# A change to a kernel

A Trainium2 kernel in raw Bass. Each change is traced through the code before it is run; then its result is given, and at the end why.

## The inputs

From the reference program:

~~~python
D_MODEL = 1024
BATCH = 1
SEQ = 512
DEPTH = 1
HEAD_DIM = 64
N_HEADS = 8
N_KV_HEADS = 2
GROUP = N_HEADS // N_KV_HEADS
WINDOW = 128
BLOCK = 128
ATTN_SCALE = HEAD_DIM ** -0.5
ATTN_WIDTH = N_HEADS * HEAD_DIM
KV_WIDTH = N_KV_HEADS * HEAD_DIM
CONV_GROUPS = 8
CONV_WIDTH = CONV_GROUPS * 64
CONV_K = 3
IN_WIDTH = ATTN_WIDTH + 2 * KV_WIDTH + 3 * CONV_WIDTH + 2 * D_MODEL
D_FF = 2816
FFN_CONV_K = 3
NORM_EPS = 1e-5
DEPTH_2 = 2
CHUNK = 64
MIX_WIDTH = D_MODEL
ATT_HEADS = 8
ATT_HEAD_DIM = 64
ATT_WIDTH = ATT_HEADS * ATT_HEAD_DIM
LEFT_CHUNKS = 8
BAND = (LEFT_CHUNKS + 1) * CHUNK
REL_CLIP = 256
RET_HEADS = 4
RET_HEAD_DIM = 128
RET_WIDTH = RET_HEADS * RET_HEAD_DIM
SPLIT_WIDTHS = (ATT_WIDTH, ATT_WIDTH, ATT_WIDTH, ATT_WIDTH,
                RET_WIDTH, RET_WIDTH, RET_WIDTH, RET_WIDTH)
IN_WIDTH_2 = sum(SPLIT_WIDTHS)
EPS = 1e-6
ROPE_BASE = 10000.0
NEG_INF = -1e30
_drawn_inputs = setup_inputs
def setup_inputs(seed=0):
    out = dict(first_inputs(seed))
    for name, value in second_inputs(seed + 1).items():
        if name != "x":
            out[name + "_2"] = value
    return out
def setup_inputs(seed=0):
    import zlib
    import numpy as np
    out = dict(_drawn_inputs(seed))
    spreads = {}
    factors = {'sinks': 7.599, 'ffn_norm': 2.922, 'rel_bias_2': 8.0, 'final_gain_2': 2.867}
    for name, (base, spread) in spreads.items():
        noise = np.random.default_rng([zlib.crc32(name.encode()), seed]).standard_normal(out[name].shape)
        drawn = base * np.exp(spread * noise) if base else spread * noise
        out[name] = __import__('jax').numpy.asarray(drawn.astype(out[name].dtype))
    for name, factor in factors.items():
        out[name] = (out[name] * factor).astype(out[name].dtype)
    return out
~~~

## The kernel

This version passes the check below. Parts that the changes do not touch are left out, as marked.

~~~python
from contextlib import ExitStack
import numpy as np
import concourse.bass as bass
from concourse import mybir
ACT = mybir.ActivationFunctionType
ALU = mybir.AluOpType
F32 = mybir.dt.float32
F32R = mybir.dt.float32r
I32 = mybir.dt.int32
AX = mybir.AxisListType
MASKED = -1e30
ROUND = float(1.5 * 2 ** 23)
WH, WL, Z = 0, 3072, 6144
XH, XL = Z, Z + 4096
QA, QB, K1A, K1B, K2, VV = Z + 8192, Z + 10240, Z + 12288, Z + 12800, Z + 13312, Z + 13824
P1H, P1L = Z + 14848, Z + 15872
MH, ML = Z + 8192, Z + 12288
AH, AL, CH, CL = Z + 16896, Z + 18944, Z + 20992, Z + 23040
GH, GL = Z + 8192, Z + 16384
AV, RVH, RVL = Z + 8192, Z + 12288, Z + 14336
YRH, YRL = AV, AV + 2048
QK = Z + 16384
P2H, P2L = Z + 21504, Z + 23168
YAH, YAL = Z + 24832, Z + 26880
R_COLS = Z + 28928
RAW, H = 0, 3072
ID = 7168
PV = 7296
PV_BIN, PV_CW, PV_FC, PV_G1, PV_G2, PV_GF, PV_GN, PV_SINK, PV_INV = 0, 34, 46, 178, 186, 194, 202, 218, 226
PV_COLS = 227
SMALL = PV + PV_COLS
COS, SIN = 7680, 8192
RB, ACC, T0 = 8704, 9216, 9728
Y = 11264
F_COLS = Y + 6760
XIN, JUNK = Y, Y + 4096
MASK, S1, P1, VF, CC, U1, CV = (Y, Y + 256, Y + 1280, Y + 3328, Y + 3840, Y + 4352, Y + 4864)
TA, TC = S1, S1 + 1024
CG, CVV, TH, TR = Y, Y + 1024, Y + 2048, Y + 2560
SB, PB, DT, HK, SG, OB, RO = (Y, Y + 1280, Y + 2560, Y + 3584, Y + 4608, Y + 5632, Y + 6144)
PARTS = [list(range(0, 8)), list(range(8, 16)), list(range(16, 22))]
RET_SLOTS = ((17, 18), (19, 20), (21, 22), (23, 24))
SLOTS = ["q1", "k1", "g0", "g1", "q2", "k2", "v4", "v5", "g2", "q3", "k3", "g3", "q4", "k4", "v6",
         "v7", "q5", "k5", "g4", "q6", "k6", "q7", "k7", "g5", "g6", "g7"]
def tall(w, c0, nk=8, k0=0):
    return [(w, [(128 * (k0 + k), 128)], c0, 128) for k in range(nk)]
def wide(w, ks, cols):
    return [(w, [(128 * k, 128)], c, 128) for k in ks for c in cols]
def qcols(ks, ts):
    out = []
    for k in ks:
        for t in ts:
            out.append(("w_in", [(128 * k, 128)], 64 * t, 64))
            out.append(("w_in", [(128 * k, 128)], 64 * (4 + t), 64))
    return out
def attn_rows(c0):
    return [("w_attn_branch", [(64 * t, 64), (64 * (4 + t), 64)], c0, 128) for t in range(4)]
def item_col(i, what):
    if i < 4:
        return {"q": 0, "k": 512, "g": 1536}[what] + 128 * i
    return {"q": 2048, "k": 2560, "g": 3584}[what] + 128 * (i - 4)
def plan():
# ... lines 63 to 89 left out
    for l in range(2):
# ... lines 91 to 93 left out
        u.append((f"{l}q0", tall(wi, item_col(0, "q"))))
        u.append((f"{l}k0", tall(wi, item_col(0, "k"))))
        for s in SLOTS:
            i = int(s[1])
# ... lines 98 to 112 left out
class Queues:
    def __init__(self):
        self.q = {e: [] for e in ("sync", "scalar", "vector", "gpsimd", "tensor")}
        self.count = {}
        self.at = {}
    def put(self, engine, name, after, fn, sem=None, step=1):
        if name is not None:
            sem = sem or engine
            self.count[sem] = self.count.get(sem, 0) + step
            assert name not in self.at, name
            self.at[name] = (sem, self.count[sem])
        for w in after:
            assert w in self.at, (name, w)
        self.q[engine].append((name, [self.at[w] for w in after], fn, sem, step))
    def A(self, name, after, fn):
        self.put("scalar", name, after, fn)
    def V(self, name, after, fn):
        self.put("vector", name, after, fn)
    def G(self, name, after, fn):
        self.put("gpsimd", name, after, fn)
    def T(self, name, after, fn):
        self.put("tensor", name, after, fn)
    def dma(self, name, after, out, src, sem, engine="sync"):
        self.put(engine, name, after, lambda e: e.dma_start(out, src), sem=sem, step=16)
    def emit(self, engine, e, sems):
        waited = {}
        for name, waits, fn, sem, step in self.q[engine]:
            for s, v in waits:
                if waited.get(s, 0) < v:
                    e.wait_ge(sems[s], v)
                    waited[s] = v
            inst = fn(e)
            if name is not None:
                inst.then_inc(sems[sem], step)
def two_blocks_kernel(nc, w_units, consts, dmat, x, pvec, positions, rel, gain, out, stop=None):
# ... lines 148 to 151 left out
    NU = len(keys)
    ctx = ExitStack()
    with ctx:
        RA = ctx.enter_context(nc.sbuf_tensor("RA", [128, R_COLS], F32R))
        FA = ctx.enter_context(nc.sbuf_tensor("FA", [128, F_COLS], F32))
        PS = [ctx.enter_context(nc.psum_tensor(f"ps{i}", [128, 512], F32)) for i in range(8)]
        Q = Queues()
        A, V, G, T, dma = Q.A, Q.V, Q.G, Q.T, Q.dma
        def R(c, n=512, p0=0, p1=128):
            return RA[p0:p1, c:c + n]
        def Rf(c, n=512, p0=0, p1=128):
            return RA[p0:p1, c:c + n].bitcast(F32)
        def F(c, n=512, p0=0, p1=128):
            return FA[p0:p1, c:c + n]
        def steps(ap, dims):
            return bass.AP(ap.tensor, ap.offset, [list(ap.ap[0])] + dims)
        def bank(b, n=512, c=0, p0=0, p1=128):
            return PS[b][p0:p1, c:c + n]
        small_next = [SMALL]
        def columns(n):
            c = small_next[0]
            small_next[0] += n
            assert small_next[0] <= COS
            return c
        def copy(dst, src):
            return lambda eng: eng.activation(dst, src, ACT.Copy)
        def func(dst, src, f, scale=1.0, bias=0.0, accum=None):
            if accum is None:
                return lambda eng: eng.activation(dst, src, f, bias=bias, scale=scale)
            return lambda eng: eng.activation(dst, src, f, bias=bias, scale=scale, accum_out=accum)
        def tt(dst, a, b, op):
            return lambda eng: eng.tensor_tensor(dst, a, b, op)
        def sub(dst, a, b):
            return tt(dst, a, b, ALU.subtract)
        def mul(dst, a, b):
            return tt(dst, a, b, ALU.mult)
        def add(dst, a, b):
            return tt(dst, a, b, ALU.add)
        def stt(dst, a, s, b, op0, op1):
            return lambda eng: eng.scalar_tensor_tensor(dst, a, s, b, op0=op0, op1=op1)
        def ts(dst, src, s1, op0, s2=None, op1=None):
            if s2 is None:
                return lambda e: e.tensor_scalar(dst, src, s1, None, op0=op0)
            return lambda e: e.tensor_scalar(dst, src, s1, s2, op0=op0, op1=op1)
        def recip(dst, src):
            return lambda e: e.reciprocal(dst, src)
        def mmul(dst, a, b, start, stop_):
            return lambda e: e.matmul(dst, a, b, start=start, stop=stop_)
        freed, held = {}, set()
        def take(x):
            assert x not in held, x
            held.add(x)
            return freed.pop(x, [])
        def free(x, *names):
            held.discard(x)
            freed[x] = list(names)
        def in_step(chains):
            chains = [c for c in chains if c is not None]
            while chains:
                chains = [c for c in chains if next(c, 0) is None]
        def staggered(chains):
            chains = list(chains)
            for n in range(len(chains) + 1):
                if n < len(chains):
                    next(chains[n], 0)
                if n:
                    in_step([chains[n - 1]])
        later = []
        def catch_up(n):
            in_step([later.pop(0)() for _ in range(min(n, len(later)))])
        midway = []
        def at_half():
            jobs = midway[:]
            del midway[:]
            for job in jobs:
                job()
# ... lines 228 to 234 left out
        def load_to(u):
            while issued[0] <= min(u, NU - 1):
                v = issued[0]
                n = widths[v]
                dma(f"raw.{v}", [f"wl.{v - 3}"] if v >= 3 else [], F(RAW + 1024 * (v % 3), n),
                    w_units[v][:, 0:n], f"raw{v % 3}")
                issued[0] += 1
# ... lines 242 to 258 left out
        def unit(key):
            u = index[key]
            prepare_to(u + 2)
            return u
        def mm3(o, sh, sl, mh, ml, start, stop_, after=(), name=None):
            T(None, after, mmul(o, sh, mh, start, False))
            T(None, [], mmul(o, sh, ml, False, False))
            T(name, [], mmul(o, sl, mh, False, stop_))
        def gemm_tall(key, b, xh, xl, nk=8, xafter=None):
            u = unit(key)
            h, l = w_slot[u]
            for k in range(nk):
                after = [f"wl.{u}"] + take(f"bank{b}") if k == 0 else []
                if xafter is not None:
                    after = after + xafter(k)
                mm3(bank(b), R(h + 128 * k, 128), R(l + 128 * k, 128), R(xh(k)), R(xl(k)),
                    k == 0, k == nk - 1, after, f"gemm.{key}" if k == nk - 1 else None)
                if k == nk // 2 - 1:
                    at_half()
        def gemm_pair(keys_, banks, xh, xl, nk=8, xafter=None):
            us = [unit(keys_[0]), index[keys_[1]]]
            for k in range(nk):
                for key, u, b in zip(keys_, us, banks):
                    h, l = w_slot[u]
                    after = [f"wl.{u}"] + take(f"bank{b}") if k == 0 else []
                    if xafter is not None:
                        after = after + xafter(k)
                    mm3(bank(b), R(h + 128 * k, 128), R(l + 128 * k, 128), R(xh(k)), R(xl(k)),
                        k == 0, k == nk - 1, after, f"gemm.{key}" if k == nk - 1 else None)
                at_half()
# ... lines 289 to 304 left out
        def token_major(key, ks, places, colw, first, last, xafter=None):
            u = unit(key)
            hw, lw = w_slot[u]
            n = 0
            for i, k in enumerate(ks):
                for t in range(4):
                    b, c = places[t]
# ... lines 312 to 321 left out
                    sh, sl = R(XH + 512 * k + 128 * t, 128), R(XL + 512 * k + 128 * t, 128)
                    T(None, after, mmul(o, sh, mh, st, False))
                    T(None, [], mmul(o, sh, ml, False, False))
                    T(fin, [], mmul(o, sl, mh, False, sp))
                    n += 1
                if i == len(ks) // 2 - 1:
                    at_half()
        ring = [0]
        def next_bank(banks):
            b = banks[ring[0] % len(banks)]
            ring[0] += 1
            return b
        tr = [0]
        def t_slot():
            s = tr[0] % 3
            tr[0] += 1
            return T0 + 512 * s, f"t{s}"
        def turn_squares(tag, src, b, after):
            for t in range(4):
                T(f"{tag}.sT" if t == 3 else None, after + ["ident"] + take(f"bank{b}") if t == 0 else [],
                  lambda e, t=t: e.transpose(bank(b, 128, 128 * t), F(src + 128 * t, 128), F(ID, 128)))
        def sum_squares(tag, b, dst):
            V(f"{tag}.ss", [f"{tag}.sT"], lambda e: e.tensor_reduce(
                F(dst, 4), bank(b).rearrange("p (t f) -> p t f", t=4), AX.X, ALU.add))
            free(f"bank{b}", f"{tag}.ss")
        def col_rstd(tag, ms, dst, tmp, after, n=4):
            A(f"{tag}.s", after, func(F(tmp, n), F(ms, n), ACT.Sqrt))
            V(f"{tag}.r", [f"{tag}.s"], recip(F(dst, n), F(tmp, n)))
            V(f"{tag}.t", [f"{tag}.r"], mul(F(tmp, n), F(ms, n), F(dst, n)))
            V(f"{tag}.u", [f"{tag}.t"], stt(F(tmp, n), F(tmp, n), -0.5, F(dst, n), ALU.mult, ALU.mult))
            V(tag, [f"{tag}.u"], stt(F(dst, n), F(tmp, n), 1.5, F(dst, n), ALU.add, ALU.mult))
        def bit_rstd(tag, ss, ms, dst, tmp, after, scale, eps, E=G):
# ... lines 354 to 365 left out
                    V(f"{tag}.u{n}", [f"{tag}.t{n}"], stt(t, t, -0.5, y, ALU.mult, ALU.mult))
                    V(last, [f"{tag}.u{n}"], stt(y, t, 1.5, y, ALU.add, ALU.mult))
                else:
                    G(f"{tag}.u{n}", [f"{tag}.t{n}"], mul(t, t, y))
                    G(f"{tag}.v{n}", [f"{tag}.u{n}"], ts(t, t, -0.5, ALU.mult, 1.5, ALU.add))
                    G(last, [f"{tag}.v{n}"], mul(y, t, y))
                prev = last
        def spread(tag, col, b, after):
            for t in range(4):
                T(tag if t == 3 else None, after + ["ident"] + take(f"bank{b}") if t == 0 else [],
                  lambda e, t=t: e.transpose(bank(b, 128, 128 * t), F(col + t, 1).to_broadcast([128, 128]),
                                             F(ID, 128)))
        def finish():
            with nc.Block() as block:
                sems = {s: ctx.enter_context(nc.semaphore(f"s_{s}")) for s in Q.count}
                @block.sync
                def _(e):
                    Q.emit("sync", e, sems)
                    for s in sorted(Q.count):
                        if s.startswith("out") or stop:
                            e.wait_ge(sems[s], Q.count[s])
                @block.scalar
                def _(e):
                    Q.emit("scalar", e, sems)
                @block.vector
                def _(e):
                    Q.emit("vector", e, sems)
                @block.gpsimd
                def _(e):
                    Q.emit("gpsimd", e, sems)
                @block.tensor
                def _(e):
                    Q.emit("tensor", e, sems)
        dma("ident", [], F(ID, 128), consts[0], "c0")
        x_cols = x[0].rearrange("(t p) c -> p t c", t=4)
        def load_x(j):
            dma(f"x.{j}", [], steps(F(XIN + 256 * j, 256), [[1024, 4], [1, 256]]),
                x_cols[:, :, 256 * j:256 * j + 256], f"x{j}")
        load_x(0)
        dma("pvec", [], F(PV, PV_COLS), pvec, "c1")
        load_to(0)
        load_x(1)
        load_to(1)
        load_x(2)
        load_x(3)
        load_to(2)
        HB, NSINK, SS, MS, RC, TMP = columns(16), columns(8), columns(4), columns(4), columns(4), columns(4)
        SQ = columns(8)
        V("one", [], lambda e: e.memset(F(TMP, 4), 1.0))
        A("table", ["one"], func(F(RC, 4), F(TMP, 4), ACT.Exp))
        xh = lambda k: XH + 512 * k
        xl = lambda k: XL + 512 * k
        xt_bank = lambda k: (0, 5, 6, 7)[k % 4]
        def turn_x(k):
            for t in range(4):
                b = xt_bank(k)
                T(f"xT.{k}" if t == 3 else None, [f"x.{k // 2}", "ident"] + take(f"bank{b}") if t == 0 else [],
                  lambda e, t=t, b=b: e.transpose(bank(b, 128, 128 * t), F(XIN + 1024 * t + 128 * k, 128), F(ID, 128)))
        def first_operand(k):
            b, gain = xt_bank(k), F(PV + PV_G1 + k, 1)
            A(f"xh.{k}", [f"xT.{k}", "pvec"], func(R(xh(k)), bank(b), ACT.Copy, scale=gain))
            yield
            V(f"xl.{k}", [f"xh.{k}"], stt(R(xl(k)), bank(b), gain, Rf(xh(k)), ALU.mult, ALU.subtract))
        def keep_x(k):
            b = xt_bank(k)
            (V if k < 4 else A)(f"h0.{k}", [f"xl.{k}"], (lambda e: e.tensor_copy(F(H + 512 * k), bank(b))) if k < 4 else copy(F(H + 512 * k), bank(b)))
            free(f"bank{b}", f"h0.{k}")
        def square_x(half):
            for t in range(4):
                A(f"ss.{half}.{t}", [f"x.{2 * half}", f"x.{2 * half + 1}"] + [f"ss.0.{t}"] * half, func(
                    F(JUNK + 512 * t, 512), F(XIN + 1024 * t + 512 * half, 512), ACT.Square, accum=F(SQ + 4 * half + t, 1)))
# ... lines 437 to 445 left out
        V("hb", ["pvec"], ts(F(HB, 16), F(PV + PV_BIN + 18, 16), 0.5, ALU.mult))
        def stacked_q(key, b, qa, qb, after, bias=None, scale=1.0, src=None):
            of = (lambda p: bank(b, 512, 0, p, p + 64)) if src is None else (lambda p: F(src[0], 512, p, p + 64))
            for n, (q, p) in enumerate(((qa, 0), (qb, 64))):
                f = ACT.Copy if bias is None else ACT.Identity
                bb = 0.0 if bias is None else F(bias, 1, p, p + 64)
                A(f"{key}.h{n}", after, func(R(q, 512, p, p + 64), of(p), f, scale=scale, bias=bb))
            yield
            for n, (q, p) in enumerate(((qa, 0), (qb, 64))):
                dst, hi = R(q, 512, 64 - p, 128 - p), Rf(q, 512, p, p + 64)
                if bias is None:
                    fn = stt(dst, of(p), scale, hi, ALU.mult, ALU.subtract)
                else:
                    fn = stt(dst, of(p), F(bias, 1, p, p + 64), hi, ALU.add, ALU.subtract)
                V(f"{key}.l{n}", [f"{key}.h1"], fn)
            free(f"bank{b}" if src is None else src[1], f"{key}.l1")
        def stacked_k(key, b, k1a, k1b, k2, after, bias=None):
            n = 0
            for k1, p in ((k1a, 0), (k1b, 64)):
                for d in (p, 64 - p):
                    src = bank(b, 512, 0, p, p + 64)
                    f = ACT.Copy if bias is None else ACT.Identity
                    bb = 0.0 if bias is None else F(bias, 1, p, p + 64)
                    A(f"{key}.h{n}", after, func(R(k1, 512, d, d + 64), src, f, bias=bb))
                    n += 1
            yield
            for n, (k1, p) in enumerate(((k1a, 0), (k1b, 64))):
                src = bank(b, 512, 0, p, p + 64)
                dst, hi = R(k2, 512, p, p + 64), Rf(k1, 512, p, p + 64)
                if bias is None:
                    fn = sub(dst, src, hi)
                else:
                    fn = stt(dst, src, F(bias, 1, p, p + 64), hi, ALU.add, ALU.subtract)
                V(f"{key}.l{n}", [f"{key}.h3"], fn)
            free(f"bank{b}", f"{key}.l1")
        def stacked_scores(o, q, k1, k2, head, i, k0, nk, after, name):
            p = 64 * head
            T(None, after, mmul(o, R(q + 128 * i, 128), R(k1 + k0, nk), True, False))
            T(name, [], mmul(o, R(q + 128 * i, 128, p, p + 64), R(k2 + k0, nk, p, p + 64), False, True))
        def stacked_v(key, b, dst, after):
            src = bank(b).rearrange("p (h d) -> p h d", h=8)
            d = lambda c: steps(R(dst + c, 64), [[128, 8], [1, 64]])
            return src, d(0), d(64)
        def normalise(tag, k, gain_col, ready, read, engine=V):
            t, tn = t_slot()
            V(f"{tag}.f{k}", [ready] + take(tn), stt(F(t), F(H + 512 * k), F(gain_col + k, 1), F(RB), ALU.mult, ALU.mult))
            A(f"{tag}.h{k}", [f"{tag}.f{k}", read], copy(R(xh(k)), F(t)))
            yield
            engine(f"{tag}.l{k}", [f"{tag}.h{k}"], sub(R(xl(k)), F(t), Rf(xh(k))))
            free(tn, f"{tag}.l{k}")
        NORMALISED = ([], [0, 1], [2, 3], [4, 5, 6, 7])
        qb = [1, 2, 3, 4]
        bin_ = PV + PV_BIN
        for g in range(4):
            gemm_wide(f"q.w{g}", [2 * g, 2 * g + 1], qb, xh, xl, g == 0, g == 3, lambda k: [f"xl.{k}"])
# ... lines 501 to 508 left out
                def spread_rstd():
                    spread("rb", RC, 0, ["rc"])
                    A("rn", ["rb"], copy(F(RB), bank(0)))
                    free("bank0", "rn")
                midway.append(spread_rstd)
            if g == 1:
                for k in range(5, 8):
                    keep_x(k)
            staggered(normalise("x0", k, PV + PV_G1, "rn", f"gemm.q.w{k // 2}", (V, G)[k % 2]) for k in NORMALISED[g])
        dma("mask", ["ss.1.3", "xT.7"], F(MASK, 256), consts[1:3].rearrange("a p q -> p a q"), "c2")
        gemm_tall("k", 5, xh, xl, 8, lambda k: [f"x0.l{k}"])
        def q_evacuate(m):
            t, tn = t_slot()
            V(f"qn.{m}", ["gemm.q.w3"] + take(tn), mul(F(t), bank(qb[m]), F(RB)))
            free(f"bank{qb[m]}", f"qn.{m}")
            yield from stacked_q(f"q{m}", qb[m], QA + 512 * m, QB + 512 * m, [f"qn.{m}"], bin_ + m, src=(t, tn))
        k_split = stacked_k("k", 5, K1A, K1B, K2, ["gemm.k"], bin_ + 4)
        staggered([q_evacuate(0), q_evacuate(1), k_split, q_evacuate(2), q_evacuate(3)])
        gemm_tall("v", 6, xh, xl)
        A("vf", ["gemm.v"], func(F(VF), bank(6), ACT.Identity, bias=F(bin_ + 5, 1)))
        free("bank6", "vf")
        stages = [(n, g) for n in range(4) for g in range(2)]
        DEN, ND, RD, SE = columns(8), columns(8), columns(8), columns(8)
        small = lambda base, s, n=4: F(base + 4 * (s % 2), n)
        def a_scores(s):
            n, g = stages[s]
            k0 = 128 * max(n - 1, 0)
            nk = 128 * (n + 1) - k0
            for t in range(4):
                b = 4 + t // 2
                after = take(f"bank{b}") if t % 2 == 0 else []
                if s == 0:
                    after = after + ["k.l1", "q3.l1"]
                stacked_scores(bank(b, nk, 256 * (t % 2)), (QA, QB)[g] + 512 * t, (K1A, K1B)[g], K2, g, n,
                               k0, nk, after, f"S.{s}.{t}")
        def a_softmax(s):
            n, g = stages[s]
            nk = 256 if n else 128
            mc = MASK if n else MASK + 128
            pb = P1 + 1024 * (s % 2)
            for t in range(4):
                b = 4 + t // 2
                head = 4 * g + t
                after = [f"S.{s}.{2 * (t // 2) + 1}", "mask"] + take(f"s1.{t}")
                V(f"m.{s}.{t}", after, lambda e, t=t, b=b, head=head: e.tensor_tensor_reduce(
                    F(S1 + 256 * t, nk), bank(b, nk, 256 * (t % 2)), F(mc, nk), -0.125,
                    F(NSINK + head, 1), ALU.add, ALU.min, small(ND + t, s, 1)))
                if t % 2:
                    free(f"bank{b}", f"m.{s}.{t}")
                A(f"e.{s}.{t}", [f"m.{s}.{t}"] + take(f"p1.{s % 2}.{t}"), func(
                    F(pb + 256 * t, nk), F(S1 + 256 * t, nk), ACT.Exp, scale=-1.0,
                    bias=small(ND + t, s, 1), accum=small(DEN + t, s, 1)))
                free(f"s1.{t}", f"e.{s}.{t}")
            V(f"sm.{s}", [f"m.{s}.3"], add(small(SE, s), F(PV + PV_SINK + 4 * g, 4), small(ND, s)))
            A(f"se.{s}", [f"sm.{s}"], func(small(SE, s), small(SE, s), ACT.Exp))
            yield
            V(f"dn.{s}", [f"se.{s}"], add(small(RD, s), small(SE, s), small(DEN, s)))
            V(f"rd.{s}", [f"dn.{s}"], recip(small(RD, s), small(RD, s)))
            for t in range(4):
                G(f"pn.{s}.{t}", [f"rd.{s}"], ts(F(pb + 256 * t, nk), F(pb + 256 * t, nk),
                                                 small(RD + t, s, 1), ALU.mult))
        def a_transpose(s):
            n, g = stages[s]
            pb = P1 + 1024 * (s % 2)
            for j in range(2 if n else 1):
                b = 6 + j
                for t in range(4):
                    after = [f"pn.{s}.3"] + take(f"bank{b}") if t == 0 else []
                    T(f"pT.{s}.{j}" if t == 3 else None, after, lambda e, t=t, j=j, b=b: e.transpose(
                        bank(b, 128, 128 * t), F(pb + 256 * t + 128 * j, 128), F(ID, 128)))
            for t in range(4):
                free(f"p1.{s % 2}.{t}", f"pT.{s}.{1 if n else 0}")
        def a_split(s):
            n, g = stages[s]
            blocks = range(2 if n else 1)
            for j in blocks:
                A(f"pTh.{s}.{j}", [f"pT.{s}.{j}"] + take(f"pt1.{j}"), copy(R(P1H + 512 * j), bank(6 + j)))
            yield
            for j in blocks:
                V(f"pTl.{s}.{j}", [f"pTh.{s}.{j}"], sub(R(P1L + 512 * j), bank(6 + j), Rf(P1H + 512 * j)))
                free(f"bank{6 + j}", f"pTl.{s}.{j}")
        def a_values(s):
            n, g = stages[s]
            nb = 2 if n else 1
            for j in range(nb):
                kb = n - nb + 1 + j
                after = [f"pTl.{s}.{j}"]
                if j == 0:
                    after = after + take("bank3") + (["vl"] if s == 0 else [])
                v = R(VV + 256 * kb + 128 * g, 128)
                T(None, after, mmul(bank(3), v, R(P1H + 512 * j), j == 0, False))
                T(f"at.{s}" if j == nb - 1 else None, [], mmul(bank(3), v, R(P1L + 512 * j), False, j == nb - 1))
            for j in range(nb):
                free(f"pt1.{j}", f"at.{s}")
        def both_halves(tag, after, head, dst):
            p, o = 64 * head, 64 - 64 * head
            A(f"{tag}.o", after, func(F(dst, 512, p, p + 64), bank(3, 512, 0, o, o + 64), ACT.Copy))
            yield
            V(tag, [f"{tag}.o"], add(F(dst, 512, p, p + 64), F(dst, 512, p, p + 64), bank(3, 512, 0, p, p + 64)))
            free("bank3", tag)
        def a_finish(s):
            n, g = stages[s]
            p0, p1 = 64 * g, 64 * g + 64
            t, tn = t_slot()
            yield from both_halves(f"as.{s}", [f"at.{s}"] + take(tn), g, t)
            d = lambda c: steps(R(c + 128 * n, 128, p0, p1), [[512, 4], [1, 128]])
            src = F(t, 512, p0, p1).rearrange("p (t q) -> p t q", t=4)
            A(f"ah.{s}", [f"as.{s}"], copy(d(AH), src))
            yield
            V(f"al.{s}", [f"ah.{s}"], sub(d(AL), src, d(AH).bitcast(F32)))
            free(tn, f"al.{s}")
# ... lines 620 to 726 left out
        def squares(tag, m, after, acc, engine=V):
            if m == 0:
                A(f"{tag}q.0", after + take(tag), func(F(acc), F(H), ACT.Square))
                return
            t, tn = t_slot()
            A(f"{tag}q.{m}", after + take(tn), func(F(t), F(H + 512 * m), ACT.Square))
            engine(f"{tag}a.{m}", [f"{tag}q.{m}", f"{tag}q.0"] + ([f"{tag}a.{m - 1}"] if m > 1 else []),
                   add(F(acc), F(acc), F(t)))
            free(tn, f"{tag}a.{m}")
        def residual(done, b, m, gain_col, tag, xread):
            V(f"{tag}h.{m}", [done], stt(F(H + 512 * m), bank(b), 0.5, F(H + 512 * m), ALU.mult, ALU.add))
            free(f"bank{b}", f"{tag}h.{m}")
            squares(tag, m, [f"{tag}h.{m}"], ACC, G)
            gain = F(PV + gain_col + m, 1)
            A(f"{tag}g.{m}", [f"{tag}h.{m}", xread], func(R(xh(m)), F(H + 512 * m), ACT.Copy, scale=gain))
            yield
            V(f"{tag}l.{m}", [f"{tag}g.{m}"], stt(R(xl(m)), F(H + 512 * m), gain, Rf(xh(m)), ALU.mult, ALU.subtract))
        mh = lambda k: MH + 512 * k
        ml = lambda k: ML + 512 * k
        def project(tag, banks, xh, xl, nk, xafter, job):
            gemm_pair([f"{tag}0", f"{tag}1"], banks[:2], xh, xl, nk, xafter)
            later.append(lambda: job(0, banks[0]))
            later.append(lambda: job(1, banks[1]))
            for m in range(2, 8):
                gemm_tall(f"{tag}{m}", banks[m], xh, xl, nk)
                later.append(lambda m=m: job(m, banks[m]))
                catch_up(2)
# ... lines 754 to 757 left out
        act_of = lambda j: j if j < 16 else j - 16
        def ffn_half(j, w, b, done, first=False):
            cb = (CG, CVV)[w] + 512 * (j % 2)
            nm = "gv"[w]
# ... lines 762 to 775 left out
        def ffn_act(j):
# ... lines 777 to 787 left out
            free(f"cg{j % 2}", f"acl.{j}")
        def half_job(j, w, b, done, first=False):
            yield from ffn_half(j, w, b, done, first)
            if w:
                yield from ffn_act(j)
# ... lines 793 to 810 left out
        def up_pair(j):
            for w, nm in ((0, "ug"), (1, "uv")):
                b = next_bank(B8)
                gemm_tall(f"{nm}{j}", b, xh, xl, 8, (lambda k: [f"x2.l{k}"]) if j == 2 else None)
                later.append(lambda b=b, w=w, nm=nm: half_job(j, w, b, f"gemm.{nm}{j}"))
                catch_up(2 if w == 0 and j % 2 == 0 and len(later) > 1 else 1)
# ... lines 817 to 819 left out
        gi = [0]
        def g_step(fn):
            prev = f"tr.{gi[0]}" if gi[0] else "tr.p"
            gi[0] += 1
            G(f"tr.{gi[0]}", [prev], fn)
# ... lines 825 to 846 left out
        TWO_PI = 6.2831845
        def trig():
            A("cos", [trig_ready], func(F(COS), prod, ACT.Sin, scale=TWO_PI))
            A("sin.a", [trig_ready], func(F(SIN, 512, 0, 64), F(t_d, 512, 0, 64), ACT.Sin, scale=TWO_PI))
            A("sin", ["sin.a"], func(F(SIN, 512, 64, 128), F(t_d, 512, 64, 128), ACT.Sin, scale=-TWO_PI))
        gh = lambda j: GH + 512 * act_of(j)
        gl = lambda j: GL + 512 * act_of(j)
        def down(part, m, b):
            V(f"d{part}h.{m}", [f"gemm.d{part}.{m}"], stt(F(H + 512 * m), bank(b), 0.5, F(H + 512 * m), ALU.mult, ALU.add))
            free(f"bank{b}", f"d{part}h.{m}")
# ... lines 857 to 877 left out
        def final_1(m, b):
# ... lines 879 to 887 left out
            else:
                G(f"f1a.{m}", [f"f1q.{m}", "f2a.0"] + ([f"f1a.{m - 1}"] if m > 1 else []), add(F(ACC), F(ACC), F(t)))
                V(f"f2a.{m}", [f"f1q.{m}", f"f2a.{m - 1}"], stt(F(SG), F(t), F(GF2 + m, 1), F(SG), ALU.mult, ALU.add))
                free(tn, f"f1a.{m}", f"f2a.{m}")
            V(f"fl.{m}", [f"fg.{m}"], stt(R(xl(m)), F(H + 512 * m), gain, Rf(xh(m)), ALU.mult, ALU.subtract))
        free("f1", "n2.sT")
        project("d2.", [next_bank(B8) for _ in range(8)], lambda k: gh(16 + k), lambda k: gl(16 + k), 6,
                lambda k: [f"acl.{16 + k}"], final_1)
        if stop == "block1":
            return finish()
        NM, DE, RD2 = columns(4), columns(4), columns(4)
        SS2, MS2, RC2, R12, TMP2 = columns(4), columns(4), columns(4), columns(4), columns(4)
        hoff = {3: 0, 0: 512, 2: 640, 1: 1024}
        eps = 1e-6
        for i in range(4):
            G(f"fill.{i}", ["acl.21", "sin"], lambda e, i=i: e.memset(
                F(SB + hoff[i] + 128 * i + 64, 64, 0, 64), -MASKED))
        for l in range(2):
            pre = str(l)
            gcol = GG if l == 0 else PV + PV_GN + 8
            xready = (lambda k: [f"fl.{k}"]) if l == 0 else (lambda k: [f"n3l.{k}"])
            rcol = R12 if l == 0 else RC
            for g in range(4):
                token_major(f"{l}v{g}", [2 * g, 2 * g + 1], [(t, 0) for t in range(4)], 512,
                            g == 0, g == 3, xready)
                if g == 0 and l == 0:
                    turn_squares("f1", ACC, 4, ["f1a.7"])
                    free("f1", "f1.sT")
                    turn_squares("f2", SG, 5, ["f2a.7"])
                    sum_squares("f1", 4, SS)
# ... lines 918 to 945 left out
                            G(f"x1.{k}", ["r1", f"z.{k}"], mul(hk, hk, F(OB)))
            if l == 0:
                free("ob", "x1.7")
            normed = lambda k: [f"{pre}x.l{k}"]
            gemm_tall(f"{l}q0", 6, xh, xl, 8, normed)
            for t in range(4):
                src, dh, dl = stacked_v("av", t, AV + 1024 * t, [])
                rc = F(rcol + t, 1)
                A(f"{pre}avh.{t}", [f"gemm.{l}v3", f"{pre}rcol"], func(dh, src, ACT.Copy, scale=rc))
                V(f"{pre}avl.{t}", [f"{pre}avh.{t}"], stt(dl, src, rc, dh.bitcast(F32), ALU.mult, ALU.subtract))
                free(f"bank{t}", f"{pre}avl.{t}")
            def item_cols(i):
                base = QK + 2560 * (i % 2)
                return [base + 512 * n for n in range(5)]
            def evac_qk(i, w, b, key):
                cols = item_cols(i)
                after = [f"gemm.{key}"]
                room = take(f"qk{i % 2}{w}")
                if i < 4:
                    if w == "q":
                        yield from stacked_q(key, b, cols[0], cols[1], after + room, scale=0.125)
                    else:
                        yield from stacked_k(key, b, cols[2], cols[3], cols[4], after + room)
                    return
                h, lo = cols[0:2] if w == "q" else cols[2:4]
                t, tn = t_slot()
                t2, tn2 = t_slot()
                V(f"{key}.a", after + ["cos"] + take(tn), mul(F(t), bank(b), F(COS)))
                V(f"{key}.b", ["sin"] + take(tn2), mul(F(t2, 512, 64, 128), bank(b, 512, 0, 0, 64), F(SIN, 512, 0, 64)))
                V(f"{key}.c", [], mul(F(t2, 512, 0, 64), bank(b, 512, 0, 64, 128), F(SIN, 512, 64, 128)))
                free(f"bank{b}", f"{key}.c")
                (G if w == "q" else V)(f"{key}.f", [f"{key}.c"], add(F(t), F(t), F(t2)))
                free(tn2, f"{key}.f")
                yield
                A(f"{key}.h", [f"{key}.f"] + room, copy(R(h), F(t)))
                yield
                (G if w == "q" else V)(f"{key}.l", [f"{key}.h"], sub(R(lo), F(t), Rf(h)))
                free(tn, f"{key}.l")
            def evac_gate(i, b, key):
                t, tn = t_slot()
                A(f"{key}.t", [f"gemm.{key}"] + take(tn), func(F(t), bank(b), ACT.Tanh, scale=0.5))
                yield
                V(f"{pre}gt.{i}", [f"{key}.t"] + take(f"sg{i % 2}"), stt(
                    F(SG + 512 * (i % 2)), F(t), 1.0, bank(b), ALU.add, ALU.mult))
                free(f"bank{b}", f"{pre}gt.{i}")
                free(tn, f"{pre}gt.{i}")
            def load_head(h):
                if h < 8:
                    src = bass.AP(rel.tensor, rel.offset + (l * 8 + h) * 768 + 129, [[1, 128], [1, 512]])
                    dma(f"{pre}hk.{h}", take(f"hk{h % 2}") + ["sin"], F(HK + 512 * (h % 2)), src, f"hk{h % 2}")
                else:
                    dma(f"{pre}D.{h}", take(f"dt{h % 2}") + ["sin"], F(DT + 512 * (h % 2)), dmat[h - 8], f"dt{h % 2}")
            def half_scores(h, half):
                item = h // 2 if h < 8 else h - 4
                cols = item_cols(item)
                for n, i in enumerate(((3, 0), (2, 1))[half]):
                    b = 4 + n
                    w = 128 * (i + 1)
                    after = take(f"bank{b}")
                    name = f"{pre}s.{h}.{i}"
                    if h < 8:
                        after = after + [f"{l}q{item}.l1", f"{l}k{item}.l1"]
                        stacked_scores(bank(b, w), cols[h % 2], cols[2 + h % 2], cols[4], h % 2, i, 0, w, after, name)
                    else:
                        after = after + [f"{l}q{item}.l", f"{l}k{item}.l"]
                        j = 3 - i
                        mm3(bank(b, w), R(cols[2] + 128 * j, 128), R(cols[3] + 128 * j, 128),
                            R(cols[0] + 128 * j, w), R(cols[1] + 128 * j, w), True, True, after, name)
                if half == 1 and (h % 2 == 1 or h >= 8):
                    free(f"qk{item % 2}q", f"{pre}s.{h}.1")
                    free(f"qk{item % 2}k", f"{pre}s.{h}.1")
            def half_soft(h, half):
                pair = ((3, 0), (2, 1))[half]
                for n, i in enumerate(pair):
                    b = 4 + n
                    w = 128 * (i + 1)
# ... lines 1022 to 1040 left out
                    A(f"{pre}e.{h}.{i}", [f"{pre}M.{h}.{i}"] + take(f"pb{i}"), func(
                        F(pc, w), F(sc, w), ACT.Exp, scale=-1.0, bias=nm, accum=F(DE + i, 1)))
                    free(f"sb{i}", f"{pre}e.{h}.{i}")
                yield
# ... lines 1045 to 1056 left out
            def half_turn(h, half):
                for n, i in enumerate(((3, 0), (2, 1))[half]):
                    if h >= 8:
                        continue
                    b = 6 + n
                    for j in range(i + 1):
                        after = [f"{pre}pn.{h}.{i}"] + take(f"bank{b}") if j == 0 else []
                        T(f"{pre}pT.{h}.{i}" if j == i else None, after, lambda e, i=i, j=j, b=b: e.transpose(
                            bank(b, 128, 128 * j), F(PB + hoff[i] + 128 * j, 128), F(ID, 128)))
                    free(f"pb{i}", f"{pre}pT.{h}.{i}")
            def half_split(h, half):
                parts = []
                for n, i in enumerate(((3, 0), (2, 1))[half]):
                    w = 128 * (i + 1)
                    if h < 8:
                        b = 6 + n
                        src = bank(b, w).rearrange("p (j q) -> p j q", j=i + 1)
                        d = lambda c, i=i: steps(R(c + 128 * i, 128), [[384, i + 1], [1, 128]])
                        parts.append((i, src, d(P2H), d(P2L), f"{pre}pT.{h}.{i}", f"bank{b}"))
                    else:
                        c = 512 * (3 - i)
# ... lines 1078 to 1113 left out
                        def split():
                            A(f"{pre}yh.{p}", [f"{pre}yg.{p}"], copy(R(YAH + 512 * p), F(t)))
                            G(f"{pre}yl.{p}", [f"{pre}yh.{p}"], sub(R(YAL + 512 * p), F(t), Rf(YAH + 512 * p)))
                            free(tn, f"{pre}yl.{p}")
# ... lines 1118 to 1123 left out
                def statistics():
                    turn_squares(f"{pre}n{h}", RO, 7, [f"{pre}oq.{h}"])
                    free("ro", f"{pre}n{h}.sT")
                    sum_squares(f"{pre}n{h}", 7, SS)
                    bit_rstd(f"{pre}n{h}", SS, MS, RC, TMP, [f"{pre}n{h}.ss"], 1.0 / 128, eps, V)
                    if l == 1 and h == 11:
                        midway.append(lambda: midway.append(scale_and_gate))
                    else:
                        midway.append(scale_and_gate)
# ... lines 1133 to 1140 left out
                    def split():
                        A(f"{pre}yh.{i}", [f"{pre}yg.{i}", f"{pre}o.7"], copy(R(YRH + 512 * n), F(t)))
                        V(f"{pre}yl.{i}", [f"{pre}yh.{i}"], sub(R(YRL + 512 * n), F(t), Rf(YRH + 512 * n)))
                        free(tn, f"{pre}yl.{i}")
# ... lines 1145 to 1210 left out
                    def evacuate(name=name, i=i, b=b, key=key):
                        yield from evac_gate(i, b, key) if name[0] == "g" else evac_qk(i, name[0], b, key)
# ... lines 1213 to 1268 left out
            FS = columns(12)
            FG = RAW
            def f_piece(t, n, half, c0, w, done):
                c = xtm[t] + 512 * half + c0
                b = fb[t][half] if c0 == 0 else fb[0][0]
                V(f"fx.{t}.{n}", [done, f"xm.{t}.{half}"], stt(
                    F(c, w), bank(b, w), 0.5, F(c, w), ALU.mult, ALU.add))
                free(f"bank{b}", f"fx.{t}.{n}")
                q, qn = t_slot()
                A(f"fq.{t}.{n}", [f"fx.{t}.{n}"] + take(qn), func(
                    F(q, w), F(c, w), ACT.Square, accum=F(FS + 3 * t + n, 1)))
                free(qn, f"fq.{t}.{n}")
            def f_finish(t, last=False):
                ms, rc, tmp = MS + t, RC + t, TMP + t
                fs = lambda n: F(FS + 3 * t + n, 1)
# ... lines 1284 to 1327 left out
            for c, tag in ((0, "f.3.1a"), (256, None)):
                for k in range(8):
                    f_mm(3, 1, k, index[f"f{k}"], c, 256, tag)
            f_finish(3, True)
        assert not later and not midway
        finish()
# ... lines 1334 to 1349 left out
def lay_out(inputs):
    a = {k: np.asarray(v) for k, v in inputs.items()}
    src = {"w_in": a["w_in"][0], "w_attn_branch": a["w_attn_branch"][0], "w_conv_branch": a["w_conv_branch"][0],
           "w_out": a["w_out"][0], "w_up": a["w_up"][0], "w_down": a["w_down"][0]}
    for l in range(2):
        src[f"w_in_2.{l}"] = a["w_in_2"][l]
        src[f"w_out_2.{l}"] = a["w_out_2"][l]
    units = plan()
    w = np.zeros((len(units), 128, 1024), np.float32)
    for n, (_, blocks) in enumerate(units):
        c = 0
        for name, rows, c0, nc_ in blocks:
            r = 0
            for r0, nr in rows:
                w[n, r:r + nr, c:c + nc_] = src[name][r0:r0 + nr, c0:c0 + nc_]
                r += nr
            c += nc_
    consts, dm, inv = host_constants()
    pv = np.zeros((128, PV_COLS), np.float32)
    b = a["b_in"][0]
    for t in range(4):
        pv[0:64, t] = b[64 * t:64 * t + 64]
        pv[64:128, t] = b[64 * (4 + t):64 * (4 + t) + 64]
    pv[:, 4:34] = b[512:].reshape(30, 128).T
    pv[:, PV_CW:PV_CW + 12] = a["conv_w"][0].reshape(3, 4, 128).transpose(2, 1, 0).reshape(128, 12)
    pv[:, PV_FC:PV_FC + 132] = a["ffn_conv_w"][0].reshape(3, 44, 128).transpose(2, 1, 0).reshape(128, 132)
    pv[:, PV_G1:PV_G1 + 8] = a["mix_norm"][0].reshape(8, 128).T
    pv[:, PV_G2:PV_G2 + 8] = a["ffn_norm"][0].reshape(8, 128).T
    pv[:, PV_GF:PV_GF + 8] = a["final_norm"].reshape(8, 128).T
    pv[:, PV_GN:PV_GN + 8] = a["norm_gain_2"][0].reshape(8, 128).T
    pv[:, PV_GN + 8:PV_GN + 16] = a["norm_gain_2"][1].reshape(8, 128).T
    pv[:, PV_SINK:PV_SINK + 8] = a["sinks"][0][None, :]
    pv[:, PV_INV] = np.concatenate([inv, inv])
    rel = np.pad(a["rel_bias_2"], ((0, 0), (0, 0), (0, 255)), mode="edge")
    return {"w_units": w, "consts": consts, "dmat": dm, "x": np.ascontiguousarray(a["x"]), "pvec": pv,
            "positions": np.ascontiguousarray(a["positions_2"]), "rel": np.ascontiguousarray(rel),
            "gain": np.ascontiguousarray(a["final_gain_2"])}
def kernel(**inputs):
    import concourse.bacc as _bacc
    from concourse.bass_utils import run_bass_kernel_spmd as _run
    arrays = lay_out(inputs)
    nc = _bacc.Bacc("TRN2", target_bir_lowering=False, num_devices=1)
    args = [nc.dram_tensor(n, v.shape, mybir.dt.from_np(v.dtype), kind="ExternalInput").ap()
            for n, v in arrays.items()]
    args.append(nc.dram_tensor("out0", (1, 512, 1024), F32, kind="ExternalOutput").ap())
    two_blocks_kernel(nc, *args)
    r = _run(nc, [arrays], core_ids=[0])
    return r.results[0]["out0"]
~~~

## The check

Each version is built for the chip and then run in the instruction-level simulator with its race detector on. The run must end, and the outputs must be finite and agree with the reference within bounds. A version can fail by a data race, a semaphore race, a deadlock, NaN or inf, wrong values, a read of memory that it has not written, or a refusal by the build. The simulator fills memory that was never written with NaN and refuses most reads of bytes that still belong to an earlier tile.

## Change 1, to the kernel above

~~~diff
--- before.py
+++ after.py
@@ -12,7 +12,8 @@
 ROUND = float(1.5 * 2 ** 23)
 WH, WL, Z = 0, 3072, 6144
 XH, XL = Z, Z + 4096
-QA, QB, K1A, K1B, K2, VV = Z + 8192, Z + 10240, Z + 12288, Z + 12800, Z + 13312, Z + 13824
+QA, QB, K1A, K1B, VV = Z + 8192, Z + 10240, Z + 12288, Z + 12800, Z + 13824
+K2A, K2B = Z + 13312, Z + 25856
 P1H, P1L = Z + 14848, Z + 15872
 MH, ML = Z + 8192, Z + 12288
 AH, AL, CH, CL = Z + 16896, Z + 18944, Z + 20992, Z + 23040
@@ -20,9 +21,10 @@
 AV, RVH, RVL = Z + 8192, Z + 12288, Z + 14336
 YRH, YRL = AV, AV + 2048
 QK = Z + 16384
-P2H, P2L = Z + 21504, Z + 23168
-YAH, YAL = Z + 24832, Z + 26880
-R_COLS = Z + 28928
+K2P = Z + 20480
+P2H, P2L = Z + 22528, Z + 24192
+YAH, YAL = Z + 25856, Z + 27904
+R_COLS = Z + 29952
 RAW, H = 0, 3072
 ID = 7168
 PV = 7296
@@ -375,6 +377,8 @@
                 T(tag if t == 3 else None, after + ["ident"] + take(f"bank{b}") if t == 0 else [],
                   lambda e, t=t: e.transpose(bank(b, 128, 128 * t), F(col + t, 1).to_broadcast([128, 128]),
                                              F(ID, 128)))
+        def zero(name, c, n, after):
+            G(name, after, lambda e: e.memset(Rf(c, n), 0.0))
         def finish():
             with nc.Block() as block:
                 sems = {s: ctx.enter_context(nc.semaphore(f"s_{s}")) for s in Q.count}
@@ -411,6 +415,8 @@
         load_to(2)
         HB, NSINK, SS, MS, RC, TMP = columns(16), columns(8), columns(4), columns(4), columns(4), columns(4)
         SQ = columns(8)
+        zero("z1a", K2A, 512, [])
+        zero("z1", K2B, 512, [])
         V("one", [], lambda e: e.memset(F(TMP, 4), 1.0))
         A("table", ["one"], func(F(RC, 4), F(TMP, 4), ACT.Exp))
         xh = lambda k: XH + 512 * k
@@ -459,7 +465,7 @@
                     fn = stt(dst, of(p), F(bias, 1, p, p + 64), hi, ALU.add, ALU.subtract)
                 V(f"{key}.l{n}", [f"{key}.h1"], fn)
             free(f"bank{b}" if src is None else src[1], f"{key}.l1")
-        def stacked_k(key, b, k1a, k1b, k2, after, bias=None):
+        def stacked_k(key, b, k1a, k1b, k2a, k2b, after, zeroed, bias=None):
             n = 0
             for k1, p in ((k1a, 0), (k1b, 64)):
                 for d in (p, 64 - p):
@@ -469,19 +475,18 @@
                     A(f"{key}.h{n}", after, func(R(k1, 512, d, d + 64), src, f, bias=bb))
                     n += 1
             yield
-            for n, (k1, p) in enumerate(((k1a, 0), (k1b, 64))):
+            for n, (k1, k2, p) in enumerate(((k1a, k2a, 0), (k1b, k2b, 64))):
                 src = bank(b, 512, 0, p, p + 64)
                 dst, hi = R(k2, 512, p, p + 64), Rf(k1, 512, p, p + 64)
                 if bias is None:
                     fn = sub(dst, src, hi)
                 else:
                     fn = stt(dst, src, F(bias, 1, p, p + 64), hi, ALU.add, ALU.subtract)
-                V(f"{key}.l{n}", [f"{key}.h3"], fn)
+                V(f"{key}.l{n}", [f"{key}.h3", zeroed], fn)
             free(f"bank{b}", f"{key}.l1")
-        def stacked_scores(o, q, k1, k2, head, i, k0, nk, after, name):
-            p = 64 * head
+        def stacked_scores(o, q, k1, k2, i, k0, nk, after, name):
             T(None, after, mmul(o, R(q + 128 * i, 128), R(k1 + k0, nk), True, False))
-            T(name, [], mmul(o, R(q + 128 * i, 128, p, p + 64), R(k2 + k0, nk, p, p + 64), False, True))
+            T(name, [], mmul(o, R(q + 128 * i, 128), R(k2 + k0, nk), False, True))
         def stacked_v(key, b, dst, after):
             src = bank(b).rearrange("p (h d) -> p h d", h=8)
             d = lambda c: steps(R(dst + c, 64), [[128, 8], [1, 64]])
@@ -522,7 +527,7 @@
             V(f"qn.{m}", ["gemm.q.w3"] + take(tn), mul(F(t), bank(qb[m]), F(RB)))
             free(f"bank{qb[m]}", f"qn.{m}")
             yield from stacked_q(f"q{m}", qb[m], QA + 512 * m, QB + 512 * m, [f"qn.{m}"], bin_ + m, src=(t, tn))
-        k_split = stacked_k("k", 5, K1A, K1B, K2, ["gemm.k"], bin_ + 4)
+        k_split = stacked_k("k", 5, K1A, K1B, K2A, K2B, ["gemm.k"], "z1", bin_ + 4)
         staggered([q_evacuate(0), q_evacuate(1), k_split, q_evacuate(2), q_evacuate(3)])
         gemm_tall("v", 6, xh, xl)
         A("vf", ["gemm.v"], func(F(VF), bank(6), ACT.Identity, bias=F(bin_ + 5, 1)))
@@ -539,7 +544,7 @@
                 after = take(f"bank{b}") if t % 2 == 0 else []
                 if s == 0:
                     after = after + ["k.l1", "q3.l1"]
-                stacked_scores(bank(b, nk, 256 * (t % 2)), (QA, QB)[g] + 512 * t, (K1A, K1B)[g], K2, g, n,
+                stacked_scores(bank(b, nk, 256 * (t % 2)), (QA, QB)[g] + 512 * t, (K1A, K1B)[g], (K2A, K2B)[g], n,
                                k0, nk, after, f"S.{s}.{t}")
         def a_softmax(s):
             n, g = stages[s]
@@ -902,6 +907,7 @@
         for i in range(4):
             G(f"fill.{i}", ["acl.21", "sin"], lambda e, i=i: e.memset(
                 F(SB + hoff[i] + 128 * i + 64, 64, 0, 64), -MASKED))
+        zero("z2", K2P, 2048, ["gemm.br7"])
         for l in range(2):
             pre = str(l)
             gcol = GG if l == 0 else PV + PV_GN + 8
@@ -955,8 +961,8 @@
                 V(f"{pre}avl.{t}", [f"{pre}avh.{t}"], stt(dl, src, rc, dh.bitcast(F32), ALU.mult, ALU.subtract))
                 free(f"bank{t}", f"{pre}avl.{t}")
             def item_cols(i):
-                base = QK + 2560 * (i % 2)
-                return [base + 512 * n for n in range(5)]
+                base, lows = QK + 2048 * (i % 2), K2P + 1024 * (i % 2)
+                return [base + 512 * n for n in range(4)] + [lows, lows + 512]
             def evac_qk(i, w, b, key):
                 cols = item_cols(i)
                 after = [f"gemm.{key}"]
@@ -965,7 +971,7 @@
                     if w == "q":
                         yield from stacked_q(key, b, cols[0], cols[1], after + room, scale=0.125)
                     else:
-                        yield from stacked_k(key, b, cols[2], cols[3], cols[4], after + room)
+                        yield from stacked_k(key, b, cols[2], cols[3], cols[4], cols[5], after + room, "z2")
                     return
                 h, lo = cols[0:2] if w == "q" else cols[2:4]
                 t, tn = t_slot()
@@ -1005,7 +1011,7 @@
                     name = f"{pre}s.{h}.{i}"
                     if h < 8:
                         after = after + [f"{l}q{item}.l1", f"{l}k{item}.l1"]
-                        stacked_scores(bank(b, w), cols[h % 2], cols[2 + h % 2], cols[4], h % 2, i, 0, w, after, name)
+                        stacked_scores(bank(b, w), cols[h % 2], cols[2 + h % 2], cols[4 + h % 2], i, 0, w, after, name)
                     else:
                         after = after + [f"{l}q{item}.l", f"{l}k{item}.l"]
                         j = 3 - i
@@ -1388,7 +1394,7 @@
     import concourse.bacc as _bacc
     from concourse.bass_utils import run_bass_kernel_spmd as _run
     arrays = lay_out(inputs)
-    nc = _bacc.Bacc("TRN2", target_bir_lowering=False, num_devices=1)
+    nc = _bacc.Bacc("TRN2", target_bir_lowering=False, num_devices=1, dynamic_dma_scratch_size=1024)
     args = [nc.dram_tensor(n, v.shape, mybir.dt.from_np(v.dtype), kind="ExternalInput").ap()
             for n, v in arrays.items()]
     args.append(nc.dram_tensor("out0", (1, 512, 1024), F32, kind="ExternalOutput").ap())
~~~

### Trace

1. The hunks in order.
 - Layout constants: K2 (Z+13312) becomes K2A at Z+13312 and K2B at Z+25856. New K2P is at Z+20480. P2H, P2L, YAH, YAL and R_COLS each move up 1024 columns.
 - New helper `zero`: a GpSimd memset through `Rf`.
 - Two start-up memsets, `z1a` (K2A) and `z1` (K2B).
 - `stacked_k` takes two low buffers and a wait `zeroed`.
 - `stacked_scores` drops `head`; its second matmul uses all 128 rows.
 - The `k_split` and `a_scores` callers follow.
 - `z2` zeroes K2P, 2048 columns, after `gemm.br7`.
 - `item_cols` returns six columns; `evac_qk` and `half_scores` follow.
 - `Bacc` gets `dynamic_dma_scratch_size=1024`.

2. Space. Z = 6144, so R_COLS = 36096 columns, or 144384 bytes. F_COLS = 11264 + 6760 = 18024 columns, or 72096 bytes. The sum is 216480 bytes. The Trainium skill's SBUF page gives 224 KiB active, 229376 bytes, less a 16 KiB descriptor scratch: 212992. The old total, 140288 + 72096 = 212384, fitted. The new one exceeds that by 3488, which is why the scratch is changed. If the scratch takes 1024 bytes per partition, 228352 remain and about 11,700 are free. That scratch serves DMAs issued from GpSimd; the printed `dma` calls all use the default `"sync"`. Whether an unseen call names gpsimd is not shown. On the printed lines the space suffices.

3. Do the new intervals overlap in the second block? QK items: item 0 is Z+16384..18432, item 1 is Z+18432..20480. K2P is Z+20480..22528: item 0 lows at 20480 and 20992, item 1 lows at 21504 and 22016, each 512 wide. P2H is 22528..24192, P2L 24192..25856, YAH 25856..27904, YAL 27904..29952 = R_COLS. The widths 1664, 1664, 2048 and 2048 equal the old ones. They are disjoint and end exactly at the allocation.

4. K2B in the first block is Z+25856..26368. GL ends at Z+16384+8192 = Z+24576 and CL at Z+25088, so nothing printed touches it before the layers. K2A keeps K2's place; at start-up only WH/WL and XH/XL below Z+8192 are in use. `zero("z1a", K2A, 512, [])` therefore needs no wait.

5. Arithmetic of the scores. `stacked_q` puts the high part of QA in rows 0..63 and the low part in rows 64..127; QB is reversed. K1A holds the high part of head 0 in both halves, so the first matmul gives qh·kh + ql·kh. For g=0 the loop `((k1a, k2a, 0), (k1b, k2b, 64))` writes K2A rows 0..63, leaving rows 64..127 at zero. The second matmul gives qh·kl + ql·0. For g=1 K2B has rows 64..127 written and rows 0..63 zero, against QB with its high part in rows 64..127. The sum is the old one plus zeros. `(K2A, K2B)[g]` and `cols[4 + h % 2]` pair with the matching query and K1 index: h=0 takes cols 0, 2, 4; h=7 takes cols 1, 3, 5.

6. Are the zeros complete before the low parts and the reads? `z1` follows `z1a` on GpSimd, and its recorded semaphore count comes after `z1a`'s. Both k.l0 and k.l1 wait `[f"{key}.h3", zeroed]`, so each overwrite of half a buffer follows the memset. `emit` skips a wait only when that engine has already waited for at least that value. Scores at s=0 wait `k.l1`, whose count includes k.l0; the memset is ordered through that Vector wait. At s=1, 4 and 7 TensorE is past that wait, and nothing printed writes K2A or K2B between. Uninitialised rows are not reached.

7. `z2` waits for `gemm.br7`. Does that cover the previous reads of Z+20480..22528? GL slots 8..11 lie exactly there, GL+4096..GL+6144. `act_of(j)` sends j=8..11 to them, while j=16..21 takes slots 0..5. Their readers are the second part's down gemms, later than a branch gemm if the name means what it suggests; so the printed wait alone may be too early.

8. What else holds `z2` back? GpSimd's queue first has `fill.i`, waiting `acl.21` and `sin`. Before them, `project("d2.", ...)` runs final_1 for all m. The catch-up calls pop 0 and 1 at m=2, 2 and 3 at m=3, then one each up to 7, given an empty `later` at entry; an older backlog would be printed nowhere. So `f1a.7` normally sits ahead of `z2` on G. It waits `f1q.7`, and f1q.7 squares the residual after the bank of gemm.d2.7 is added; its exact wait is in final_1's left-out lines.

9. On TensorE the skill's TensorE page says MATMULs start and complete in program order, so a finished gemm.d2.7 means the earlier down gemms have finished reading. G passes f1a.7's wait before it can start `z2`. The suspicion from step 7 closes on that chain, with final_1's wait as its unseen link. Writes acl.8..11 precede those reads. If `gemm.br7` were not a recorded name, `put` would assert; the plan that names units is partly left out, so this rests on hidden lines.

10. Can the second block lose its zeros? Items 4 to 7 use `cols[0:2]` and `cols[2:4]`, all below Z+20480. Items 0..3 rewrite only rows 0..63 of cols[4] and rows 64..127 of cols[5], in both layers. So layer 1 finds the zeros made once. Reuse: item 2 takes `qk0k`, freed by the scores of item 0; A's h0..h3 wait that room, and V's low writes wait h3. The write follows the reads of both low buffers, because the free names the last half of the odd head.

11. Moved P2L and YAH over older bytes: P2L now touches CL's tail, Z+24192..25088, and YAH covers K2B. CL belongs to the branch phase and K2B to the first scores. Printed second-block writes of P2 come behind `pT`, a TensorE instruction queued after those reads; YAH follows the later attention outputs. Same-engine matmul completion orders the old reads ahead.

12. Legality. GpSimd writes SBUF only, and fp32 memset through a bitcast has zero bits, which read equally as float32r. Whether the builder objects to a float32r operand whose bytes were set through an fp32 view is not something the Trainium skill says. Both operands of the second matmul start at partition 0 with 128 rows. No cycle appears: `z1` has no wait, and `z2` waits an earlier gemm while V waits `z2` later, after the fills that already existed.

13. Weighing. No certain fault was found. The riskiest new access is the `z2` memset over former GL slots, held by GpSimd's earlier wait on `f1q.7` rather than by its own named wait. Next come the builder's view of the memset bytes and the scratch size. The forecast is a pass.

Verdict before the run: it passes the check (chance of passing: 82 in 100).

### Result

The version passed the check. It also gave the right result on a Trainium2 chip.

## Why change 1 passed

A near version failed with a data race:

~~~text
RaceCondition: Serialization hazard (Pool instruction with Q7 core 0 writing SBUF partitions 64-79 then Pool instruction with Q7 core 4 writing SBUF partitions 64-79): the earlier instruction is Pool instruction #5 and engine Pool is only synchronized with Pool instructions through #4 when the current instruction issues; two Q7 cores both reading, or both writing, the same 16 SBUF partitions at the same time can corrupt data and hang the Pool engine (seen on trn2 hardware). Make the Pool engine wait for the earlier instruction's completion before it issues the current one.
Earlier instruction:
[cut]
~~~

From that version to this one (the hunks that bear on the fault; 5 others are left out):

~~~diff
--- before.py
+++ after.py
@@ -378,6 +378,6 @@
                   lambda e, t=t: e.transpose(bank(b, 128, 128 * t), F(col + t, 1).to_broadcast([128, 128]),
                                              F(ID, 128)))
-        def zero_rows(name, c, p, after):
-            G(name, after, lambda e: e.memset(Rf(c, 512, p, p + 64), 0.0))
+        def zero(name, c, n, after):
+            G(name, after, lambda e: e.memset(Rf(c, n), 0.0))
         def finish():
             with nc.Block() as block:
@@ -416,6 +416,6 @@
         HB, NSINK, SS, MS, RC, TMP = columns(16), columns(8), columns(4), columns(4), columns(4), columns(4)
         SQ = columns(8)
-        zero_rows("za", K2A, 64, [])
-        zero_rows("zb", K2B, 0, [])
+        zero("z1a", K2A, 512, [])
+        zero("z1", K2B, 512, [])
         V("one", [], lambda e: e.memset(F(TMP, 4), 1.0))
         A("table", ["one"], func(F(RC, 4), F(TMP, 4), ACT.Exp))
@@ -483,5 +483,5 @@
                 else:
                     fn = stt(dst, src, F(bias, 1, p, p + 64), hi, ALU.add, ALU.subtract)
-                V(f"{key}.l{n}", [f"{key}.h3"], fn)
+                V(f"{key}.l{n}", [f"{key}.h3", zeroed], fn)
             free(f"bank{b}", f"{key}.l1")
         def stacked_scores(o, q, k1, k2, i, k0, nk, after, name):
@@ -908,7 +908,5 @@
             G(f"fill.{i}", ["acl.21", "sin"], lambda e, i=i: e.memset(
                 F(SB + hoff[i] + 128 * i + 64, 64, 0, 64), -MASKED))
-        for par in range(2):
-            zero_rows(f"zp.{par}.0", K2P + 1024 * par, 64, ["gemm.br7"])
-            zero_rows(f"zp.{par}.1", K2P + 1024 * par + 512, 0, [])
+        zero("z2", K2P, 2048, ["gemm.br7"])
         for l in range(2):
             pre = str(l)
~~~

The change puts extra memsets on Pool, and they could most easily have broken against Pool's other work. `e.memset(Rf(c, n), 0.0)` uses the default `p0=0, p1=128`, so core k writes partitions 16k to 16k+15, as in Pool's other full-height instructions. Overlapping shares then stay on one core.

The near version's `Rf(c, 512, p, p + 64)` with `p` 64 counts cores from partition 64, so core 0 writes 64-79. A full-height Pool instruction gives those partitions to core 4. The message states the deciding rule: two cores must not write the same 16 partitions at once, so Pool must wait for the earlier instruction.

The pair is cut. The earlier one is likely `za`, given its low number; the `zp` memsets at 64 have the same shape. The later one is not `zb`: its 64 rows from 0 use cores 0-3 only. It must start at 0 and reach past partition 64.

Full height also zeroes the rows that receive the low parts, so `[f"{key}.h3", zeroed]` must order those writes after the memset, and it does.

The trace in hindsight. The forecast was right. Step 6 decided what it could: the memsets are ordered before the low writes and the score reads. The trace never asked which Q7 core writes which partitions, although two added memsets stand side by side on Pool; the full-height operand that avoids the hazard went unremarked, and step 13 ranked another access as riskiest. Steps 8 and 9 rested on left-out lines of final_1, step 7 on what the name `gemm.br7` suggests, and step 2 on the unprinted effect of the scratch setting. The pass settles that the build accepts the space, the float32r operand and that name, and that the detector found no race over the old GL columns.

To carry over. When Pool instructions are added on a partition slice, count the Q7 cores from each operand's start partition and compare them with every other Pool instruction, neighbouring or not, where no wait for the earlier one's completion (or explicit drain of Pool) stands between; where full height replaces a slice, check that later writes into it wait for the fill.
